# A change to a kernel

A Trainium2 kernel in raw Bass. Each change is traced through the code before it is run; then its result is given, and at the end why.

## The inputs

From the reference program:

~~~python
D_MODEL = 1024
BATCH = 1
SEQ = 512
DEPTH = 1
N_HEADS = 8
QK_NOPE_DIM = 64
QK_ROPE_DIM = 32
V_HEAD_DIM = 64
Q_LORA_RANK = 256
KV_LORA_RANK = 128
ATTN_WIDTH = N_HEADS * V_HEAD_DIM
CONV_WIDTH = 512
CONV_K = 3
N_BRANCH = 2
BRANCH_WIDTH = 512
D_FF = 2816
N_SUB = 3
ROPE_THETA = 10000.0
Q_BLOCK = 128
EPS = 1e-6
IN_COLS = Q_LORA_RANK + KV_LORA_RANK + QK_ROPE_DIM + 3 * CONV_WIDTH + N_BRANCH * D_MODEL
GRID_W = 64
CTX_LEN = 256
D_FOURIER = 256
FOURIER_GROUPS = 4
D_CONV = 256
CONV_WIDTH_2 = 31
N_NA_HEADS = 8
NA_HEAD_DIM = 64
D_NA = N_NA_HEADS * NA_HEAD_DIM
WIN_ROWS = 8
WIN_COLS = 16
QKV_START = D_FOURIER + 2 * D_CONV
KV_START = QKV_START + D_NA
D_IN = QKV_START + 3 * D_NA
D_MIX = D_FOURIER + D_CONV + D_NA
D_FF_2 = 4 * D_MODEL
N_MOD = 6
RMS_EPS = 1e-6
LN_EPS = 1e-5
_drawn_inputs = setup_inputs
def setup_inputs(seed=0):
    out = dict(first_inputs(seed))
    for name, value in second_inputs(seed + 1).items():
        if name != "x":
            out[name + "_2"] = value
    return out
def setup_inputs(seed=0):
    import zlib
    import numpy as np
    out = dict(_drawn_inputs(seed))
    spreads = {}
    factors = {'b_ada': 2.979,
     'q_a_norm': 8.0,
     'kv_a_norm': 8.0,
     'q_norm_nope': 8.0,
     'k_norm_nope': 8.0,
     'q_norm_rope': 8.0,
     'k_norm_rope': 8.0,
     'norm1_g_2': 4.511,
     'conv_dw_b_2': 30.781,
     'conv_norm_g_2': 20.909,
     'conv_norm_b_2': 49.707,
     'conv_pw_b_2': 44.007,
     'na_rpb_2': 8.0,
     'norm2_g_2': 3.664}
    for name, (base, spread) in spreads.items():
        noise = np.random.default_rng([zlib.crc32(name.encode()), seed]).standard_normal(out[name].shape)
        drawn = base * np.exp(spread * noise) if base else spread * noise
        out[name] = __import__('jax').numpy.asarray(drawn.astype(out[name].dtype))
    for name, factor in factors.items():
        out[name] = (out[name] * factor).astype(out[name].dtype)
    return out
~~~

## The kernel

This version passes the check below. Parts that the changes do not touch are left out, as marked.

~~~python
import numpy as np
import concourse.bass as bass
from concourse import mybir
from contextlib import ExitStack, contextmanager
F32 = mybir.dt.float32
F32R = mybir.dt.float32r
I32 = mybir.dt.int32
ALU = mybir.AluOpType
ACT = mybir.ActivationFunctionType
AX = mybir.AxisListType
P = 128
D = 1024
KC = D // P
S = 512
TT = S // P
CTX = 256
FF = 2816
# ... lines 18 to 20 left out
DQ = DN + DR
# ... lines 22 to 35 left out
DH = 64
# ... lines 37 to 40 left out
RING = 4
LEAD = 3
STRIP = KC * P
GEM = 256
GEM_RING = 4
# ... lines 46 to 48 left out
U_FFN0 = 0
# ... lines 50 to 61 left out
V_NORM, V_N1G, V_N2G, V_FIN = 0, 24, 32, 40
V_QA, V_KVA, V_DWB, V_LNG, V_LNB, V_PWB, V_CONV, V_ROWS = 48, 50, 51, 53, 55, 57, 59, 71
C_1, C_2, C_CTX = 0, 8, 16
M_2, M_CTX, M_COLS = 72, 120, 136
A_1, A_2, A_CTX, A_COLS = 0, 24, 40, 48
class Tally:
    def __init__(self, sem):
        self.sem, self.n, self.it, self.per, self.start = sem, 0, None, 0, 0
# ... lines 70 to 74 left out
    def add(self, k=1):
        self.n += k
        return self.n if self.it is None else self.it * self.per + self.n
# ... lines 78 to 88 left out
def block_pair_kernel(nc, a, out):
    with ExitStack() as ctx:
        place = [(nc.sbuf_base + 63) // 64 * 64]
        def sb(name, shape, dt=F32, over=None):
            size = int(np.prod(shape[1:])) * 4
            offset = place[0] if over is None else over
            if over is None:
                place[0] += (size + 63) // 64 * 64
            t = nc.alloc_sbuf_tensor_at(name, shape, dt, offset=offset)
            where[name] = offset
            return t
        where = {}
        X = sb("X", [P, KC * S])
        H_HI = sb("H_HI", [P, KC * S], F32R)
        H_LO = sb("H_LO", [P, KC * S], F32R)
        place[0] += 64
        COL3 = sb("COL3", [P, 2 * CK2])
        CSIL = sb("CSIL", [P, 3 * KC])
        RMS = sb("RMS", [P, 2 * TT])
        A_HI = sb("A_HI", [P, KC * S], F32R)
        A_LO = sb("A_LO", [P, KC * S], F32R)
# ... lines 110 to 112 left out
        COL1 = sb("COL1", [P, V_ROWS + 1])
        CRAW = sb("CRAW", [P, 3 * KC])
        COL2 = sb("COL2", [P, M_CTX])
        IDENT = sb("IDENT", [P, P])
        ONES = sb("ONES", [P, P])
        FLIP = sb("FLIP", [P, P])
        SUM32 = sb("SUM32", [P, 32])
        MOD = sb("MOD", [P, M_COLS])
        AMOD = sb("AMOD", [P, A_COLS])
# ... lines 122 to 125 left out
        SQ = sb("SQ", [P, 2 * S])
        UN = sb("UN", [P, 2 * S])
        NRM = sb("NRM", [P, 4 * S], over=where["SQ"])
# ... lines 129 to 132 left out
        SSUM = sb("SSUM", [P, S])
# ... lines 134 to 137 left out
        GBUF = sb("GBUF", [P, GEM_RING * KC * GEM], over=scratch)
        GACC = sb("GACC", [P, 2 * GEM], over=scratch + GEM_RING * KC * GEM * 4)
        PBUF = sb("PBUF", [P, 3 * KC * GEM], over=scratch + 35 * 1024)
# ... lines 141 to 198 left out
        RPB = sb("RPB", [P, H * SPAN_IN + 16], over=where["H_LO"] + 4 * S * 4)
        assert where["RPB"] + H * SPAN_IN * 4 + 64 <= where["COL3"]
        CSQ = sb("CSQ", [P, 2 * S], over=where["CV"])
        UC = sb("UC", [P, TT * S], over=where["SQ"])
        PT2 = sb("PT2", [P, 3 * S], over=where["RPB"])
        PROB2 = sb("PROB2", [P, 4 * S], over=where["SQ"])
        XTOK = sb("XTOK", [P, TT * D], over=where["A_HI"])
# ... lines 206 to 212 stand in the diff
        def sem(name):
            return ctx.enter_context(nc.semaphore(name))
        raw_in = [sem(f"raw_in{i}") for i in range(RING)]
        hi_ready = sem("hi_ready")
        lo_ready = sem("lo_ready")
        strip_done = sem("strip_done")
        bank_free = sem("bank_free")
        rows_in = sem("rows_in")
# ... lines 221 to 228 stand in the diff
        cols_turned = sem("cols_turned")
        cols_ready = sem("cols_ready")
        cond_in = sem("cond_in")
        cond_ready = sem("cond_ready")
        x_turned = sem("x_turned")
        x_ready = sem("x_ready")
        mod_summed = sem("mod_summed")
        sq_ready = sem("sq_ready")
        sq_used = sem("sq_used")
        stat_ready = sem("stat_ready")
        std_ready = sem("std_ready")
        diag_ready = sem("diag_ready")
        rinv_ready = sem("rinv_ready")
        un_ready = sem("un_ready")
        nhi_ready = sem("nhi_ready")
        h_ready = sem("h_ready")
# ... lines 245 to 248 left out
        pool_seq = sem("pool_seq")
# ... lines 250 to 320 left out
        def chunk(t, k, n=S):
            return t[:, bass.ds(k * n, n)]
# ... lines 323 to 334 left out
            return VW[:, half * 4 * S:(half + 1) * 4 * S].rearrange("p (t f) -> p t f", t=4)[:, :, c * P:(c + 1) * P]
        def window_bank(n):
            b = bank[4 + n % 4][:, :]
# ... lines 338 to 343 stand in the diff
        w2 = [rows_of(a["ffn_w2"][0, f]) for f in range(2)]
        w_in, w_out = rows_of(a["w_in"][0]), rows_of(a["w_out"][0])
        w_branch = rows_of(a["w_branch"][0].rearrange("g k d -> (g k) d"))
# ... lines 347 to 368 left out
        def _(sp):
            def load_strip(u, slot, src):
                dst = strip_of(RAW, slot)[:, 0:src.shape[1] * src.shape[2]]
                sp.wait_ge(lo_ready, u + 1)
                sp.dma_start(dst.rearrange("p (k n) -> p k n", k=src.shape[1]), src).then_inc(raw_in[slot], 16)
            def load_gem(slot, src):
                dst = GBUF[:, slot * KC * GEM:(slot + 1) * KC * GEM].rearrange("p (k n) -> p k n", k=KC)
                sp.dma_start(dst, src).then_inc(gem_in[slot], 16)
# ... lines 377 to 380 left out
            def load_gem_after(slot, seq, src):
                sp.wait_ge(gem_done, seq - (GEM_RING - 1))
                load_gem(slot, src)
            def load_ffn(u, f, seq, w13, w2, src):
                for part, (c0, chunks) in enumerate(FFN_PARTS):
                    ups, tile_up, downs, tile_down = GEM_PLAN[f][part]
                    per = up_turn(ups, chunks)
                    def turn(it, first=0):
                        for j in range(2 * per):
                            col = (it * per + (j // 2 + c0)) * P + (j % 2) * FF
                            if j >= first:
                                load_strip(it * 2 * per + (u + j), (u + j) % RING, w13[:, :, bass.ds(col, P)])
# ... lines 393 to 399 stand in the diff
                        with loop(sp, chunks // per) as it:
                            turn(it)
                    u, seq = u + 2 * chunks, seq + ups
                    for m in range(KC):
                        load_strip(u + m, (u + m) % RING, w2[:, c0:c0 + chunks, m * P:(m + 1) * P])
# ... lines 405 to 407 left out
                    u, seq = u + KC, seq + downs
            def rows(dst, names):
                at = 0
                for name in names:
# ... lines 412 to 414 left out
                    sp.dma_start(dst[at:at + n, :], flat.rearrange("(r p) -> r p", p=P)).then_inc(rows_in, 16)
                    at += n
            def ada(t):
# ... lines 418 to 443 stand in the diff
            sp.dma_start(FREQ[:, :], a["rope_freq"]).then_inc(head_in, 16)
            sp.dma_start(CAUSAL[:, :], a["causal"]).then_inc(head_in, 16)
            flat = a["na_rpb_2"].rearrange("a h r c -> (a h r c)")
            n, pad = H * RPB_R * RPB_C, WIN
            for to, frm, size in ((pad, 0, n), (0, 0, pad), (pad + n, n - pad, pad)):
                sp.dma_start(rpb[to:to + size], flat[frm:frm + size]).then_inc(rpb_in, 16)
            at = 0
            for name, n in (("q_norm_nope", DN), ("k_norm_nope", DN), ("q_norm_rope", DR), ("k_norm_rope", DR)):
                sp.dma_start(HEADW[:, at:at + n], a[name].to_broadcast([P, n])).then_inc(head_in, 16)
# ... lines 453 to 456 left out
            for part in (0, 2, 1):
                u = U_CONV + 4 * (0, 2, 1)[part]
                load_strips(u, 4, lambda m: w_in[:, :, i3 + part * CW + m * P:i3 + part * CW + (m + 1) * P])
                if part == 0:
                    sp.wait_ge(strip_done, U_LATENT + RING)
                    sp.dma_start(UQ[:, :].rearrange("p (k n) -> p k n", k=2), rows_of(a["w_uq"][0])).then_inc(up_in, 16)
                    sp.dma_start(UKV[:, :], a["w_ukv"][0]).then_inc(up_in, 16)
# ... lines 464 to 466 left out
            sp.wait_ge(mlo_ready, KC)
# ... lines 468 to 471 left out
            for s, col in enumerate(IN2_COLS):
                load_strip(U_IN2 + s, (U_IN2 + s) % RING, w_in2[:, :, col:col + P])
                if s == 8:
                    sp.wait_ge(strip_done, U_IN2 + 1 + RING)
# ... lines 476 to 478 left out
                    sp.dma_start(DFEAT[:, :], a["dft_feat"]).then_inc(table_in, 16)
                    sp.dma_start(MASK[:, :], a["near"].rearrange("p v k -> p (v k)")).then_inc(table_in, 16)
                    sp.dma_start(WF[:, :].rearrange("p (k n) -> p k n", k=2), rows_of(a["w_fourier_2"][0])).then_inc(table_in, 16)
                    sp.dma_start(PW[:, :].rearrange("p (k n) -> p k n", k=2), rows_of(a["conv_pw_w_2"][0])).then_inc(table_in, 16)
            load_strips(U_OUT2, RING, lambda m: w_out2[:, :, bass.ds(m * P, P)])
            sp.wait_ge(strip_done, U_OUT2 + RING)
            sp.wait_ge(rpb_in, 16 * 3)
            for r in range(ROWS):
                src = bass.AP(rpb.tensor, r * RPB_C, [[1, QC], [RPB_R * RPB_C, H], [1, SPAN_IN]])
                sp.dma_start(RPB[r * QC:(r + 1) * QC, 0:H * SPAN_IN].rearrange("p (h c) -> p h c", h=H), src).then_inc(table_in, 16)
# ... lines 489 to 493 left out
            for t in range(TT):
                sp.wait_ge(ytok_act, t + 1)
                sp.wait_ge(ytok_dve, t + 1)
                sp.dma_start(out[0, t * P:(t + 1) * P, :], YTOK[:, t * D:(t + 1) * D]).then_inc(out_done, 16)
            sp.wait_ge(out_done, 16 * TT)
        @block.gpsimd
        def _(pool):
            pool.memset(IDENT[:, :], 0.0).then_inc(pool_seq, 1)
            pool.memset(ONES[:, :], 1.0).then_inc(const_ready, 1)
# ... lines 503 to 538 stand in the diff
            pool.memset(QZ[:, :], 0.0).then_inc(zeros_ready, 1)
            for norms in range(4, 6):
                sum_squares(norms)
        @block.tensor
        def _(pe):
            def wait_strip(u):
                pe.wait_ge(lo_ready, u + (1 + RING))
                pe.wait_ge(bank_free, u + 1)
# ... lines 547 to 555 left out
            def strip(u, slot, hi, lo, chunks=KC, n=S, cols=P, each=None):
                wait_strip(u)
                for k in range(chunks):
                    if each is not None:
                        pe.wait_ge(each[0], each[1] + k + 1)
                    mm = products(bank[slot][0:cols, 0:n], slot, [(k, k)], hi, lo, n, cols,
                                  first=k == 0, last=k == chunks - 1)
                mm.then_inc(strip_done, 1)
            def strips(u0, count, hi, lo, chunks=KC, n=S, each=None):
# ... lines 565 to 575 stand in the diff
                        pe.matmul(bank[s][:, :], W_HI[:, cut], chunk(hi, k), start=k == 0, stop=False)
                        pe.matmul(bank[s][:, :], W_LO[:, cut], chunk(hi, k), start=False, stop=False)
                    pe.wait_ge(each[2], each[3] + k + 1)
                    for s, cut in zip(slots, at):
# ... lines 580 to 587 stand in the diff
            h, nhi, alo = Tally(h_ready), Tally(nhi_ready), Tally(alo_ready)
            h.n = alo.n = 2
            pe.sem_inc(strip_done, RING)
            def keep_warm(count, b=7):
                for _ in range(count):
                    pe.matmul(bank[b][:, 0:P], IDENT[:, :], ONES[:, :], start=True, stop=True)
            def stat(b=4, warm=4):
                pe.wait_ge(sq_used, sq.add(KC - 1))
                for t in range(TT):
                    pe.matmul(bank[b][:, t:t + 1], SSUM[:, t * P:(t + 1) * P], ONES[:, 0:1], start=t == 0, stop=False)
                keep_warm(warm)
                pe.wait_ge(sq_ready, sq_last.add(KC))
                for t in range(TT):
                    mm = pe.matmul(bank[b][:, t:t + 1], SQ[:, S + t * P:S + (t + 1) * P], ONES[:, 0:1], start=False, stop=t == TT - 1)
                mm.then_inc(stat_ready, 1)
            def spread(warm=4):
                keep_warm(warm)
                for t in range(TT):
                    pe.wait_ge(diag_ready, diag.add())
                    mm = pe.matmul(bank[4][:, t * P:(t + 1) * P], ONES[:, :], DIAG[:, t * P:(t + 1) * P], start=True, stop=True)
                mm.then_inc(rinv_ready, 1)
                keep_warm(2 * warm)
            def fold(c0, c1, tiles):
                pe.wait_ge(gem_done, tiles)
                for r in range(4):
                    mm = pe.matmul(bank[5][32 * r:32 * r + 32, c0:c1], SUM32[:, :],
                                   FOLDED[:, 4 * c0 + r:4 * c1:4], start=True, stop=True)
                mm.then_inc(mod_summed, 1)
            def normed():
# ... lines 617 to 626 stand in the diff
                    after_up[i]()
                    strips(u, KC, A_HI, A_LO, chunks, each=widened(chunks))
                    u += KC
                    after_down[i]()
# ... lines 631 to 660 left out
            def mixer1():
# ... lines 662 to 694 left out
                for n in range(2 * H):
                    if n >= 4:
                        pe.wait_ge((turn_act, turn_dve)[n % 2], n // 2 - 1)
                    for t in range(TT):
                        at = (t * H + n // 2) * DQ
# ... lines 700 to 740 left out
            def mixer2():
# ... lines 742 to 757 left out
                each = normed()[2:]
# ... lines 759 to 785 left out
                def over_tokens(c, tiles=range(TT)):
                    for t in tiles:
                        for i, table in enumerate((TCOS, TSIN)):
                            at = t * S + (2 * c + i) * P
# ... lines 790 to 858 left out
            def turn_back(half):
                for t in range(TT):
# ... lines 861 to 864 left out
                            pe.wait_ge(y_ready, k + 1)
                        mm = pe.transpose(bank[4 - 4 * half + t][:, k % 4 * P:(k % 4 + 1) * P],
                                          YT[:, k * S + t * P:k * S + (t + 1) * P], IDENT[:, :])
# ... lines 868 to 906 stand in the diff
            ffn(U_FFN1, [lambda: fold(64, M_2, T_ADA),
                         nothing, lambda: fold(M_2, M_CTX, T_2)], [nothing, context, nothing])
            mixer2()
            mlp()
            stat(TT - 1, warm=0)
            turn_back(1)
        @block.scalar
        def _(act):
            def split_hi(u, slot, turn):
                act.wait_ge(raw_in[slot], turn * 16 + 16)
                act.wait_ge(strip_done, u + 1)
                act.activation(strip_of(W_HI, slot), strip_of(RAW, slot), ACT.Copy).then_inc(hi_ready, 1)
# ... lines 919 to 923 left out
            std, nhi, hsum = Tally(stat_ready), Tally(nhi_ready), Tally(head_sum)
            def square(k, j):
                act.activation(SQ[:, j * S:(j + 1) * S], chunk(X, k), ACT.Square).then_inc(sq_ready, 1)
            def token_rms(b=4):
                act.wait_ge(stat_ready, std.add())
                act.activation(RMS[:, 0:TT], bank[b][:, 0:TT], ACT.Sqrt, bias=CONST[:, 0:1], scale=1.0 / D).then_inc(std_ready, 1)
            def norm(shift, between=None):
                for k in range(KC):
                    act.wait_ge(un_ready, un.add())
                    act.activation(chunk(H_HI, k), chunk(NRM, k % 4), ACT.Identity,
                                   bias=MOD[:, shift + k:shift + k + 1]).then_inc(nhi_ready, 1)
                    if between is not None and k % 2:
                        between(k // 2)
# ... lines 937 to 1041 left out
            def mixer2():
# ... lines 1043 to 1099 left out
                for c in range(2):
                    act.wait_ge(z_ready, c + 1)
                    act.activation(chunk(ACC, c), chunk(ACC, c), ACT.Silu, bias=COL1[:, V_LNB + c:V_LNB + c + 1],
                                   scale=COL1[:, V_LNG + c:V_LNG + c + 1]).then_inc(act_ready, 1)
# ... lines 1104 to 1115 left out
            def mlp():
                token_rms()
                norm(M_2 + 3 * KC)
                for part in range(MLP_PARTS):
                    u = U_MLP + 2 * KC * part
                    with loop(act, KC // RING) as it:
                        for j in range(RING):
# ... lines 1123 to 1125 left out
                                           ACT.Relu).then_inc(silu_ready, 1)
                            act.wait_ge(bank_free, it * RING + (u + j + 1 + RING))
                            act.activation(chunk(A_HI, it * RING + j), HF[:, j % 2 * S:(j % 2 + 1) * S],
                                           ACT.Copy).then_inc(ahi_ready, 1)
# ... lines 1130 to 1154 stand in the diff
                u += 2 * chunks
                down(u, KC - 1 if i == 2 else 0)
                u += KC
            mixer1()
            token_rms()
            norm(48)
            u = U_FFN1
            for i, (_, chunks) in enumerate(FFN_PARTS):
                ffn_up(u, chunks)
                u += 2 * chunks
                if i == 1:
# ... lines 1166 to 1170 left out
                    act.activation(STAT[:, 200:202], STAT[:, 200:202], ACT.Sqrt, bias=CONST[:, 0:1],
                                   scale=1.0 / D).then_inc(ctx_std, 1)
                down(u, 3 * (KC - 1) if i == 2 else 0)
                u += KC
                if i == 1:
                    for k in range(KC):
                        act.wait_ge(ctx_full, k + 1)
                        act.activation(chunk(C_HI, k, CTX), chunk(HF, k % 4, CTX), ACT.Copy).then_inc(chi_ready, 1)
# ... lines 1179 to 1187 left out
        def _(dve):
            seq = Tally(dve_seq)
            def after(ins):
                ins.then_inc(dve_seq, 1)
                dve.wait_ge(dve_seq, seq.add())
            def split_lo(u, slot):
                dve.wait_ge(hi_ready, u + 1)
                dve.tensor_tensor(strip_of(W_LO, slot), strip_of(RAW, slot), strip_of(W_HI, slot).bitcast(F32),
                                  ALU.subtract).then_inc(lo_ready, 1)
            def split_next(u0, it, j, per=RING):
                u = u0 + j + LEAD
                if not isinstance(it, int) or it * per + u < STRIPS:
                    split_lo(it * per + u, u % RING)
            silu, ahi, nhi, std = Tally(silu_ready), Tally(ahi_ready), Tally(nhi_ready), Tally(std_ready)
            hsq, hstd, rinv = Tally(head_sq), Tally(head_std), Tally(rinv_ready)
# ... lines 1203 to 1209 stand in the diff
                for k in range(KC):
                    if k < 2:
                        ins = dve.tensor_scalar(acc[k], g[:, k * GEM:(k + 1) * GEM], CSIL[:, vec + k:vec + k + 1], None, ALU.mult)
                    else:
                        dve.wait_ge(dve_seq, seq.add(0) - 1)
                        ins = dve.scalar_tensor_tensor(out=acc[k % 2], in0=g[:, k * GEM:(k + 1) * GEM],
# ... lines 1216 to 1219 left out
                dve.wait_ge(dve_seq, seq.add(0))
                after(dve.tensor_tensor(acc[0], acc[0], acc[1], ALU.add))
                after(dve.transpose(GTURN[:, :], acc[0]))
                return dve.tensor_reduce(FOLDED[:, bass.ds(at * FOLD, FOLD)],
                                         GTURN[:, :].rearrange("p (b i) -> p b i", i=32), AX.X, ALU.add)
            def gem_step(slot, seq_no, vec, at, also=None):
                dve.wait_ge(gem_in[slot], gem_of[slot].add(16))
                if not isinstance(seq_no, int) or seq_no:
                    dve.wait_ge(gem_done, seq_no)
# ... lines 1229 to 1235 stand in the diff
                after(dve.tensor_tensor(MOD[:, c0:c1], bank[5][:, c0:c1], COL2[:, bias:bias + c1 - c0], ALU.add))
            def factors(dst, scale, weight):
                return dve.scalar_tensor_tensor(out=AMOD[:, dst:dst + KC], in0=MOD[:, scale:scale + KC], scalar=1.0,
                                                in1=COL1[:, weight:weight + KC], op0=ALU.add, op1=ALU.mult)
            def half_gate(i):
                return dve.tensor_scalar(GHALF[:, i * KC:(i + 1) * KC], MOD[:, i * 24 + 16:i * 24 + 24], 0.5, None, ALU.mult)
            def token_factors():
                dve.wait_ge(std_ready, std.add())
                after(dve.reciprocal(RMS[:, TT:], RMS[:, 0:TT]))
                for t in range(TT):
                    dve.tensor_scalar(DIAG[:, t * P:(t + 1) * P], IDENT[:, :], RMS[:, TT + t:TT + t + 1], None,
                                      ALU.mult).then_inc(diag_ready, 1)
            def norm(factor, shift, between=None):
                dve.wait_ge(rinv_ready, rinv.add())
                start = h_own.n
                def normed(k):
                    if k >= 4:
                        dve.wait_ge(h_ready, start + k - 3)
                    dve.scalar_tensor_tensor(out=chunk(NRM, k % 4), in0=chunk(X, k), scalar=AMOD[:, factor + k:factor + k + 1],
                                             in1=bank[4][:, :], op0=ALU.mult, op1=ALU.mult).then_inc(un_ready, 1)
                normed(0)
                normed(1)
                for k in range(KC):
                    dve.wait_ge(nhi_ready, nhi.add())
                    dve.scalar_tensor_tensor(out=chunk(H_LO, k), in0=chunk(NRM, k % 4), scalar=MOD[:, shift + k:shift + k + 1],
                                             in1=chunk(H_HI, k).bitcast(F32), op0=ALU.add, op1=ALU.subtract).then_inc(h_ready, 1)
                    h_own.add()
                    if k + 2 < KC:
                        normed(k + 2)
                    if between is not None and k % 2:
                        between(k // 2)
# ... lines 1267 to 1286 left out
            def down(u0, gate, gate0, seq_no=0, vec=None, tile=None, gem_at=()):
                def turn(it, strips):
                    for j in strips:
                        split_next(u0, it, j)
                        dve.wait_ge(strip_done, it * RING + (u0 + j + 1 + RING))
                        dve.scalar_tensor_tensor(out=chunk(X, it * RING + j), in0=bank[(u0 + j) % RING][:, :],
                                                 scalar=gate[:, bass.ds(it * RING + (gate0 + j), 1)],
                                                 in1=chunk(X, it * RING + j), op0=ALU.mult, op1=ALU.add).then_inc(bank_free, 1)
                        if u0 + KC == STRIPS:
                            dve.wait_ge(bank_free, u0 + j + 1 + RING)
                            dve.tensor_scalar(chunk(YT, j), chunk(X, j), COL1[:, V_FIN + j:V_FIN + j + 1], None,
                                              ALU.mult).then_inc(y_ready, 1)
                        if j in gem_at:
                            g = gem_at.index(j)
                            gem_step(g, seq_no + g, vec, tile(0, g))
# ... lines 1302 to 1306 left out
            def ffn(u, f, seq_no, vec, gate0, also, after_up, after_down):
                for part, (_, chunks) in enumerate(FFN_PARTS):
                    ups, tile_up, downs, tile_down = GEM_PLAN[f][part]
                    ffn_up(u, chunks, ups, seq_no, vec, tile_up, also)
                    after_up[part]()
                    u, seq_no = u + 2 * chunks, seq_no + ups
                    down(u, GHALF, gate0, seq_no, vec, tile_down, GEM_AFTER if downs else ())
                    after_down[part]()
                    u, seq_no = u + KC, seq_no + downs
# ... lines 1316 to 1467 left out
            def mixer2():
# ... lines 1469 to 1538 left out
                def outputs():
                    for i, m in enumerate((2, 3, 0, 1)):
                        dve.wait_ge(mix_hi, i + 1)
                        lo, hi = chunk(A_LO, m), chunk(A_HI, m).bitcast(F32)
# ... lines 1543 to 1574 left out
            def nothing():
# ... lines 1576 to 1590 left out
            def context_rms():
                dve.wait_ge(ctx_std, 1)
                after(dve.reciprocal(STAT[:, 204:206], STAT[:, 200:202]))
                for j in range(2):
                    dve.tensor_scalar(CTOK[:, j * D:(j + 1) * D], CTOK[:, j * D:(j + 1) * D], STAT[:, 204 + j:205 + j], None,
                                      ALU.mult).then_inc(ctx_ready, 1)
            def context():
                mod_columns(M_CTX, M_COLS, M_2)
                dve.sem_inc(ctx_mod, 1)
                after(factors(A_CTX, M_CTX + KC, V_N1G))
                for k in range(KC + 1):
                    if k < KC:
# ... lines 1603 to 1605 left out
                        dve.tensor_scalar(chunk(HF, k % 4, CTX), bank[(4, 6, 7, 5)[k // 2]][:, k % 2 * CTX:(k % 2 + 1) * CTX],
                                          AMOD[:, A_CTX + k:A_CTX + k + 1], MOD[:, M_CTX + k:M_CTX + k + 1],
                                          ALU.mult, ALU.add).then_inc(ctx_full, 1)
                    if k >= 1:
                        dve.wait_ge(chi_ready, k)
                        dve.tensor_tensor(chunk(C_LO, k - 1, CTX), chunk(HF, (k - 1) % 4, CTX),
                                          chunk(C_HI, k - 1, CTX).bitcast(F32), ALU.subtract).then_inc(clo_ready, 1)
# ... lines 1613 to 1629 stand in the diff
            norm(A_1 + 2 * KC, 48)
            ffn(U_FFN1, 1, T_ADA, C_2, 2 * KC, C_CTX, [last_gate, context_rms, second_modulation], [nothing, context, nothing])
            mixer2()
            mlp()
            dve.wait_ge(std_ready, std.add())
            after(dve.reciprocal(RMS[:, TT:], RMS[:, 0:TT]))
            dve.sem_inc(y_scaled, 1)
            for t in range(TT):
                dve.wait_ge(y_turned, TT + t + 1)
                dve.tensor_scalar(YTOK[:, t * D + S:(t + 1) * D], bank[t][:, :], RMS[:, TT + t:TT + t + 1],
                                  None, ALU.mult).then_inc(ytok_dve, 1)
# ... lines 1641 to 1645 left out
def constants():
    f = 1.0 / np.float32(10000) ** (np.arange(0, DR, 2, dtype=np.float32) / np.float32(DR))
    feat = np.arange(DH)
    turn = 2 * np.pi * np.outer(feat, feat) / DH
    two = np.kron(np.eye(2), np.cos(turn)), np.kron(np.eye(2), np.sin(turn))
    tok = np.arange(S)
    turn = 2 * np.pi * (np.outer(tok, tok) % S) / S
# ... lines 1653 to 1679 left out
~~~

## The check

Each version is built for the chip and then run in the instruction-level simulator with its race detector on. The run must end, and the outputs must be finite and agree with the reference within bounds. A version can fail by a data race, a semaphore race, a deadlock, NaN or inf, wrong values, a read of memory that it has not written, or a refusal by the build. The simulator fills memory that was never written with NaN and refuses most reads of bytes that still belong to an earlier tile.

## Change 1, to the kernel above

~~~diff
--- before.py
+++ after.py
@@ -206,7 +206,9 @@
         ROWS1 = sb("ROWS1", [V_ROWS, P], over=where["A_LO"])
         ROWS2 = sb("ROWS2", [M_CTX, P], over=where["A_LO"] + 512)
         ROWS3 = sb("ROWS3", [2 * CK2, P], over=where["A_LO"] + 1024)
-        GROW = sb("GROW", [1, 3 * GEM], over=where["A_LO"] + 2048)
+        GROW = sb("GROW", [P, 4 * GEM], over=where["A_LO"] + 2048)
+        CWIDE = sb("CWIDE", [P, KC * 32], over=where["A_LO"] + 6144)
+        PBUF3 = sb("PBUF3", [P, KC * GEM], over=where["A_LO"] + 8192)
         YT = sb("YT", [P, KC * S], over=where["H_HI"])
         YTOK = sb("YTOK", [P, TT * D], over=where["A_HI"])
         bank = [ctx.enter_context(nc.psum_tensor(f"bank{i}", [P, S], F32)) for i in range(8)]
@@ -221,8 +223,9 @@
         x_in = sem("x_in")
         gem_in = [sem(f"gem_in{i}") for i in range(GEM_RING)]
         gem_done = sem("gem_done")
-        pe_gem_in = [sem(f"pe_gem_in{i}") for i in range(3)]
-        pe_gem_done = sem("pe_gem_done")
+        pe_gem_in = [sem(f"pe_gem_in{i}") for i in range(4)]
+        cwide_zero = sem("cwide_zero")
+        cwide_ready = sem("cwide_ready")
         grow_ready = sem("grow_ready")
         ident_ready = sem("ident_ready")
         const_ready = sem("const_ready")
@@ -338,6 +341,15 @@
             return b if n >= 8 else b.rearrange("p (t f) -> p t f", t=4)
         def strip_of(t, slot):
             return t[:, slot * STRIP:(slot + 1) * STRIP]
+        def first_tile(n):
+            if n < GEM_RING:
+                return GBUF[:, n * KC * GEM:(n + 1) * KC * GEM]
+            if n < GEM_RING + 3:
+                return PBUF[:, (n - GEM_RING) * KC * GEM:(n - GEM_RING + 1) * KC * GEM]
+            return PBUF3[:, :]
+        first_in = gem_in + pe_gem_in
+        def of_pair(t, p):
+            return t[:, 0:2 * KC].rearrange("p (s k) -> p s k", s=2)[:, :, 2 * p:2 * p + 2]
         def rows_of(w):
             return w.rearrange("(k p) n -> p k n", p=P)
         w13 = [rows_of(a["ffn_w13"][0, f]) for f in range(2)]
@@ -393,7 +405,7 @@
                             if ups and j % 2 and j // 2 < GEM_RING:
                                 load_gem_after(j // 2, it * GEM_RING + (seq + j // 2), src(tile_up(it, j // 2)))
                     if u == U_FFN0:
-                        turn(0, LEAD)
+                        turn(0, RING)
                         for it in range(1, chunks // per):
                             turn(it)
                     else:
@@ -418,26 +430,22 @@
                 return w_ada[:, :, bass.ds(t * GEM, GEM)]
             def ada2(t):
                 return ada_2[:, :, bass.ds((t - T_ADA) * GEM, GEM)]
+            for i in range(TT):
+                sp.dma_start(XTOK[:, i * D:(i + 1) * D], a["x"][0, i * P:(i + 1) * P, :]).then_inc(x_in, 16)
             with nc.allow_non_contiguous_dma(reason="1024 numbers, 8 to a partition"):
                 for i, name in enumerate(("c", "c_2", "c_ctx_2")):
                     v = a[name] if len(a[name].shape) > 1 else a[name].unsqueeze(0)
                     sp.dma_start(CRAW[:, i * KC:(i + 1) * KC], v.rearrange("a (k p) -> p (a k)", p=P)).then_inc(cond_in, 16)
-            for t in range(GEM_RING):
-                load_gem(t, ada(t))
-                if t == 1:
+            for n in range(2 * TT):
+                sp.dma_start(first_tile(n).rearrange("p (k n) -> p k n", k=KC), ada(n // 2 + n % 2 * TT)).then_inc(first_in[n], 16)
+                if n == 1:
                     rows(ROWS1, ["norm_w", "norm1_g_2", "norm2_g_2", "final_norm_g_2", "q_a_norm", "kv_a_norm", "conv_dw_b_2",
                                  "conv_norm_g_2", "conv_norm_b_2", "conv_pw_b_2", "conv_w"])
                     rows(ROWS2, ["b_ada", "ada_b_2"])
                     rows(ROWS3, ["conv_dw_w_2"])
-                    for i in range(TT):
-                        sp.dma_start(XTOK[:, i * D:(i + 1) * D], a["x"][0, i * P:(i + 1) * P, :]).then_inc(x_in, 16)
-                else:
-                    i = (0, None, 1, 2)[t]
-                    sp.dma_start(PBUF[:, i * KC * GEM:(i + 1) * KC * GEM].rearrange("p (k n) -> p k n", k=KC),
-                                 ada(5 + i)).then_inc(pe_gem_in[i], 16)
-            load_gem_after(0, GEM_RING, ada(GEM_RING))
-            for j in range(LEAD):
-                load_strip(U_FFN0 + j, j, w13[0][:, :, j // 2 * P + j % 2 * FF:j // 2 * P + j % 2 * FF + P])
+                    for j in range(LEAD):
+                        load_strip(U_FFN0 + j, j, w13[0][:, :, j // 2 * P + j % 2 * FF:j // 2 * P + j % 2 * FF + P])
+            load_strip(U_FFN0 + LEAD, LEAD, w13[0][:, :, P + FF:2 * P + FF])
             load_ffn(U_FFN0, 0, 8, w13[0], w2[0], ada)
             with nc.allow_non_contiguous_dma(reason="512 positions, one to a partition"):
                 sp.dma_start(POS[:, :], a["positions"].rearrange("a (t p) -> p (a t)", p=P)).then_inc(head_in, 16)
@@ -503,36 +511,34 @@
             pool.memset(CONST[:, 0:1], EPS).then_inc(const_ready, 1)
             pool.memset(CONST[:, 1:2], LN_EPS).then_inc(const_ready, 1)
             pool.memset(RPB[:, H * SPAN_IN:], 0.0)
-            pool.memset(SSUM[:, :], 0.0).then_inc(pool_seq, 1)
+            pool.memset(CWIDE[:, :], 0.0).then_inc(cwide_zero, 1)
             pool.wait_ge(pool_seq, 1)
             pool.affine_select(out=IDENT[:, :], in_=IDENT[:, :], compare_op=ALU.not_equal, fill=1.0, base=0,
                                pattern=[[-1, P]], channel_multiplier=1).then_inc(ident_ready, 1)
             pool.wait_ge(ident_ready, 1)
             pool.tensor_tensor(SUM32[:, :], IDENT[:, 0:32], IDENT[:, 32:64], ALU.add).then_inc(pool_seq, 1)
             for i in (2, 3):
-                pool.wait_ge(pool_seq, i + 1)
+                pool.wait_ge(pool_seq, i)
                 pool.tensor_tensor(SUM32[:, :], SUM32[:, :], IDENT[:, 32 * i:32 * i + 32], ALU.add).then_inc(pool_seq, 1)
-            pool.wait_ge(pool_seq, 5)
+            pool.wait_ge(pool_seq, 4)
             pool.sem_inc(const_ready, 1)
             pool.memset(FLIP[:, :], 0.0).then_inc(pool_seq, 1)
-            pool.wait_ge(pool_seq, 6)
+            pool.wait_ge(pool_seq, 5)
             pool.affine_select(out=FLIP[:, :], in_=FLIP[:, :], compare_op=ALU.not_equal, fill=1.0, base=1 - P,
                                pattern=[[1, P]], channel_multiplier=1).then_inc(flip_ready, 1)
             sq, seq = Tally(sq_ready), Tally(pool_seq)
-            seq.n = 6
+            seq.n = 5
+            sq.n = KC
             def sum_squares(clear):
-                if clear:
-                    pool.wait_ge(stat_ready, clear)
-                    pool.memset(SSUM[:, :], 0.0).then_inc(pool_seq, 1)
-                    seq.add()
-                pool.wait_ge(pool_seq, seq.n)
+                pool.wait_ge(stat_ready, clear)
+                pool.memset(SSUM[:, :], 0.0).then_inc(pool_seq, 1)
+                pool.wait_ge(pool_seq, seq.add())
                 for k in range(KC - 1):
                     pool.wait_ge(sq_ready, sq.add())
                     pool.tensor_tensor(SSUM[:, :], SSUM[:, :], SQ[:, k % 2 * S:(k % 2 + 1) * S], ALU.add).then_inc(pool_seq, 1)
                     pool.wait_ge(pool_seq, seq.add())
                     pool.sem_inc(sq_used, 1)
                 sq.add()
-            sum_squares(0)
             for norms in range(1, 4):
                 sum_squares(norms)
             pool.wait_ge(stat_ready, 4)
@@ -565,11 +571,14 @@
                 with loop(pe, count // RING) as it:
                     for j in range(RING):
                         strip(it * RING + (u0 + j), (u0 + j) % RING, hi, lo, chunks, n, each=each if j == 0 else None)
-            def first_strips(u0, hi, lo, each):
-                for j in range(LEAD):
-                    wait_strip(u0 + j)
+            def first_strips(u0, hi, lo, each, before={}):
                 slots = [(u0 + j) % RING for j in range(LEAD)]
                 for k in range(KC):
+                    if k in before:
+                        before[k]()
+                    if k == 0:
+                        for j in range(LEAD):
+                            wait_strip(u0 + j)
                     at = [slice(s * STRIP + k * P, s * STRIP + (k + 1) * P) for s in slots]
                     pe.wait_ge(each[0], each[1] + k + 1)
                     for s, cut in zip(slots, at):
@@ -580,8 +589,8 @@
                         mm = pe.matmul(bank[s][:, :], W_HI[:, cut], chunk(lo, k), start=False, stop=k == KC - 1)
                         if k == KC - 1:
                             mm.then_inc(strip_done, 1)
-            def new_strips(u0, count, hi, lo, each):
-                first_strips(u0, hi, lo, each)
+            def new_strips(u0, count, hi, lo, each, before={}):
+                first_strips(u0, hi, lo, each, before)
                 strip(u0 + LEAD, (u0 + LEAD) % RING, hi, lo)
                 strips(u0 + RING, count - RING, hi, lo)
             sq, sq_last, diag = Tally(sq_used), Tally(sq_ready), Tally(diag_ready)
@@ -617,10 +626,10 @@
                 return nhi_ready, nhi.add(KC) - KC, h_ready, h.add(KC) - KC
             def widened(chunks):
                 return alo_ready, alo.add(chunks) - chunks
-            def ffn(u, after_up, after_down):
+            def ffn(u, after_up, after_down, before={}):
                 for i, (_, chunks) in enumerate(FFN_PARTS):
                     if i == 0:
-                        new_strips(u, 2 * chunks, H_HI, H_LO, normed())
+                        new_strips(u, 2 * chunks, H_HI, H_LO, normed(), before)
                     else:
                         strips(u, 2 * chunks, H_HI, H_LO)
                     u += 2 * chunks
@@ -868,39 +877,48 @@
                     mm.then_inc(y_turned, 1)
             def nothing():
                 pass
-            def modulate(i):
-                pe.wait_ge(pe_gem_in[i], 16)
-                for k in range(KC):
-                    mm = pe.matmul(bank[(6, 7, 5)[i]][0:1, 0:GEM], CSIL[:, C_1 + k:C_1 + k + 1],
-                                   PBUF[:, (i * KC + k) * GEM:(i * KC + k + 1) * GEM], start=k == 0, stop=k == KC - 1)
-                mm.then_inc(pe_gem_done, 1)
+            def modulate(p):
+                for i in range(2):
+                    pe.wait_ge(first_in[2 * p + i], 16)
+                    tile = first_tile(2 * p + i)
+                    for k in range(KC):
+                        g = k % 4
+                        mm = pe.matmul(bank[6 + p % 2][32 * g:32 * g + 32, i * GEM:(i + 1) * GEM], CWIDE[:, 32 * k:32 * k + 32],
+                                       tile[:, k * GEM:(k + 1) * GEM], start=k < 4, stop=k >= 4)
+                    mm.then_inc(gem_done, 1)
+            def turn_modulation(p):
+                pe.wait_ge(grow_ready, p + 1)
+                for i in range(2):
+                    for c in range(2):
+                        at = (p % 2 * 2 + i) * GEM + c * P
+                        mm = pe.matmul(bank[5][:, i * KC + 2 * p + c:i * KC + 2 * p + c + 1], GROW[:, at:at + P], ONES[:, 0:1],
+                                       start=True, stop=True)
+                mm.then_inc(mod_summed, 1)
             pe.wait_ge(ident_ready, 1)
-            pe.wait_ge(cond_ready, 1)
-            modulate(0)
             pe.wait_ge(x_in, 16 * TT)
             for k in range(KC):
                 if k >= RING:
                     pe.wait_ge(x_ready, k - RING + 1)
+                    pe.wait_ge(sq_ready, k - RING + 1)
                 for t in range(TT):
                     mm = pe.transpose(bank[k % RING][:, t * P:(t + 1) * P], XTOK[:, t * D + k * P:t * D + (k + 1) * P],
                                       IDENT[:, :])
                 mm.then_inc(x_turned, 1)
-            modulate(1)
+            pe.wait_ge(cwide_ready, 1)
+            modulate(0)
             pe.wait_ge(const_ready, 4)
-            stat(warm=0)
             pe.wait_ge(x_ready, KC)
+            pe.wait_ge(sq_ready, KC)
             pe.wait_ge(rows_in, 16 * 14)
             for b, rows, dst in ((0, ROWS1, V_ROWS), (1, ROWS2, M_CTX), (2, ROWS3, 2 * CK2)):
                 pe.transpose(bank[b][:, 0:dst], rows[:, :], IDENT[0:dst, 0:dst]).then_inc(cols_turned, 1)
-            modulate(2)
-            spread(warm=0)
-            pe.wait_ge(grow_ready, 3)
-            for c in range(3 * GEM // P):
-                pe.matmul(bank[5][:, 10 + c:11 + c], GROW[0:1, c * P:(c + 1) * P], ONES[0:1, 0:1], start=True, stop=True)
-            fold(0, 10, 5)
-            keep_warm(8)
+            stat(warm=0)
+            turn_modulation(0)
+            spread()
             ffn(U_FFN0, [lambda: fold(16, 24, 12),
-                         nothing, lambda: fold(24, 64, 32)], [nothing] * 3)
+                         nothing, lambda: fold(24, 64, 32)], [nothing] * 3,
+                {0: lambda: modulate(1), 1: lambda: turn_modulation(1), 2: lambda: modulate(2),
+                 3: lambda: turn_modulation(2), 4: lambda: modulate(3), 5: lambda: turn_modulation(3)})
             mixer1()
             stat()
             spread()
@@ -1130,25 +1148,28 @@
                     down(u + KC, 5 * (KC - 1) if part == MLP_PARTS - 1 else 0)
             act.wait_ge(cond_in, 16 * 3)
             act.activation(CSIL[:, :], CRAW[:, :], ACT.Silu).then_inc(cond_ready, 1)
+            act.wait_ge(cwide_zero, 1)
+            act.activation(CWIDE[:, :].rearrange("p (k i) -> p k i", i=32)[:, :, 0], CRAW[:, 0:KC], ACT.Silu).then_inc(cwide_ready, 1)
             for k in range(KC):
                 act.wait_ge(x_turned, k + 1)
-                act.activation(chunk(X, k), bank[k % RING][:, :], ACT.Copy).then_inc(x_ready, 1)
-                act.wait_ge(x_ready, k + 1)
                 if k >= 2:
                     act.wait_ge(sq_used, k - 1)
-                square(k, k % 2)
-            token_rms()
+                act.activation(SQ[:, k % 2 * S:(k % 2 + 1) * S], bank[k % RING][:, :], ACT.Square).then_inc(sq_ready, 1)
+            def first_rows(p):
+                act.wait_ge(gem_done, 2 * p + 2)
+                if p >= 2:
+                    act.wait_ge(mod_summed, p - 1)
+                act.activation(GROW[:, p % 2 * 2 * GEM:(p % 2 + 1) * 2 * GEM], bank[6 + p % 2][:, :], ACT.Copy).then_inc(grow_ready, 1)
+            first_rows(0)
             for i, (dst, b) in enumerate(((COL1[:, 0:V_ROWS], 0), (COL2[:, :], 1), (COL3[:, :], 2))):
                 act.wait_ge(cols_turned, i + 1)
                 act.activation(dst, bank[b][:, 0:dst.shape[1]], ACT.Copy).then_inc(cols_ready, 1)
             act.sem_inc(bank_free, RING)
+            token_rms()
             for u in range(LEAD):
                 act.wait_ge(raw_in[u], 16)
                 act.activation(strip_of(W_HI, u), strip_of(RAW, u), ACT.Copy).then_inc(hi_ready, 1)
-            for i in range(3):
-                act.wait_ge(pe_gem_done, i + 1)
-                act.activation(GROW[:, i * GEM:(i + 1) * GEM], bank[(6, 7, 5)[i]][0:1, 0:GEM], ACT.Copy).then_inc(grow_ready, 1)
-            norm(0)
+            norm(0, lambda p: first_rows(p + 1) if p < 3 else None)
             u = U_FFN0
             for i, (_, chunks) in enumerate(FFN_PARTS):
                 ffn_up(u, chunks)
@@ -1203,7 +1224,12 @@
             gem_seq = KC + 2
             h_own, alo_own = Tally(h_ready), Tally(alo_ready)
             h_own.n = alo_own.n = 2
+            for k in range(KC):
+                nhi.add()
+                h_own.add()
             gem_of = [Tally(gem_in[i]) for i in range(GEM_RING)]
+            for t in gem_of:
+                t.add(16)
             def gem_tile(slot, vec, at):
                 g = GBUF[:, slot * KC * GEM:(slot + 1) * KC * GEM]
                 acc = GACC[:, 0:GEM], GACC[:, GEM:]
@@ -1229,7 +1255,7 @@
                 if also is not None:
                     after(gem_tile(slot, also, at + (T_2 - T_ADA)))
                 gem_tile(slot, vec, at).then_inc(gem_done, 1)
-            summed = [0]
+            summed = [4]
             def mod_columns(c0, c1, bias):
                 summed[0] += 1
                 dve.wait_ge(mod_summed, summed[0])
@@ -1613,17 +1639,36 @@
             dve.sem_inc(lo_ready, RING)
             dve.sem_inc(h_ready, 2)
             dve.sem_inc(alo_ready, 2)
-            dve.wait_ge(cond_ready, 1)
-            for t in range(5):
-                gem_step(t % GEM_RING, t, C_1, t)
+            for k in range(KC):
+                dve.wait_ge(x_turned, k + 1)
+                dve.tensor_copy(chunk(X, k), bank[k % RING][:, :]).then_inc(x_ready, 1)
+                if 1 <= k < KC - 1:
+                    dve.wait_ge(sq_ready, k + 1)
+                    lhs = SQ[:, 0:S] if k == 1 else SSUM[:, :]
+                    after(dve.tensor_tensor(SSUM[:, :], lhs, SQ[:, k % 2 * S:(k % 2 + 1) * S], ALU.add))
+                    dve.sem_inc(sq_used, 2 if k == 1 else 1)
+            dve.wait_ge(x_ready, KC)
             token_factors()
             for u in range(LEAD):
                 split_lo(u, u)
-            dve.wait_ge(cols_ready, 2)
-            mod_columns(0, 16, 0)
-            after(factors(A_1, KC, V_NORM))
-            dve.sem_inc(gem_done, 3)
-            norm(A_1, 0)
+            dve.wait_ge(cols_ready, 3)
+            dve.wait_ge(cond_ready, 1)
+            for p in range(4):
+                dve.wait_ge(mod_summed, p + 1)
+                after(dve.tensor_tensor(of_pair(MOD, p), of_pair(bank[5], p), of_pair(COL2, p), ALU.add))
+                after(dve.scalar_tensor_tensor(out=AMOD[:, A_1 + 2 * p:A_1 + 2 * p + 2], in0=MOD[:, KC + 2 * p:KC + 2 * p + 2], scalar=1.0,
+                                               in1=COL1[:, V_NORM + 2 * p:V_NORM + 2 * p + 2], op0=ALU.add, op1=ALU.mult))
+                if p == 0:
+                    dve.wait_ge(rinv_ready, rinv.add())
+                for k in (2 * p, 2 * p + 1):
+                    if k >= 4:
+                        dve.wait_ge(h_ready, 2 + k - 3)
+                    dve.scalar_tensor_tensor(out=chunk(NRM, k % 4), in0=chunk(X, k), scalar=AMOD[:, A_1 + k:A_1 + k + 1],
+                                             in1=bank[4][:, :], op0=ALU.mult, op1=ALU.mult).then_inc(un_ready, 1)
+                for k in (2 * p, 2 * p + 1):
+                    dve.wait_ge(nhi_ready, k + 1)
+                    dve.scalar_tensor_tensor(out=chunk(H_LO, k), in0=chunk(NRM, k % 4), scalar=MOD[:, k:k + 1],
+                                             in1=chunk(H_HI, k).bitcast(F32), op0=ALU.add, op1=ALU.subtract).then_inc(h_ready, 1)
             ffn(U_FFN0, 0, 8, C_1, 0, None, [first_gate, nothing, mixer_modulation], [nothing] * 3)
             mixer1()
             token_factors()
~~~

### Trace

1. Hunks in order.
- GROW becomes [P, 1024] at A_LO+2048. CWIDE [P, 256] lands at A_LO+6144 and PBUF3 [P, 2048] at A_LO+8192.
- Semaphores: `pe_gem_in` grows to 4, `cwide_zero` and `cwide_ready` are new, and `pe_gem_done` goes.
- Helpers `first_tile`, `first_in` and `of_pair` are added.
- SP: x is loaded first, then eight ada tiles, and strip 3 early; `turn(0, RING)`.
- Pool: the SSUM memset and `sum_squares(0)` go, and pool_seq values are renumbered.
- PE: `first_strips` takes `before`; `modulate` and `turn_modulation` use banks 5, 6 and 7.
- ACT: squares come straight from banks 0-3, plus `first_rows`.
- DVE: copies X, sums squares, and has a pairwise first norm; `summed=[4]`, gem_of starts at 16.

2. Space. A_LO is 8·512·4 = 16384 bytes. GROW spans 2048-6144, CWIDE 6144-7168 and PBUF3 8192-16384, which ends exactly at the limit. ROWS3 at 1024 is 512 bytes wide. Nothing overlaps. A_LO's own first writer is the FFN widening, which needs a finished first strip. That strip's `strip_done` is issued at k=7, after `turn_modulation(3)` at k=5. The Trainium skill's TensorE page says matmuls complete in program order, so every GROW, CWIDE and PBUF3 read is over.

3. Tile numbering. n=2p+i loads `ada(n // 2 + n % 2 * TT)` = ada(p+4i), columns 2p+8i+c in units of 128. `turn_modulation` writes bank 5 column `i * KC + 2 * p + c`, the same number. For p=3, i=1, c=1 that is column 15. `of_pair` picks 2p, 2p+1, 8+2p and 9+2p, which match.

4. Modulation arithmetic. CWIDE column 32k holds silu(c) chunk k, and the other 31 are zero from Pool's memset, ordered by `cwide_zero`. Quadrant g receives k=g with start, then k=g+4. Does the i=1 start spoil i=0? It clears written bits, not data, and i=0 has finished accumulating. GROW thus has all 128 rows written, and multiplying by `ONES[:, 0:1]` sums the four quadrant rows. The values are right.

5. Bank 5 reuse. `turn_modulation(1)` runs at before[1], after k=0 has waited for h_ready 3. DVE raises that after its pair-0 read of bank 5. `turn_modulation(2)` follows k=2 (pair 1), and (3) follows k=4 (pair 2). All are ordered.

6. Banks 6 and 7. modulate(2) rewrites bank 6 after PE waited grow_ready 1, and modulate(3) rewrites bank 7 after grow_ready 2. `keep_warm` writes bank 7 in `spread`, before modulate(1) on the same queue. GROW slot 0 is rewritten by first_rows(2) after mod_summed 1, and slot 1 by first_rows(3) after mod_summed 2.

7. Could the chain deadlock? PE: modulate(0), stat, turn(0), spread, modulate(1), k=0, turn(1), k=1, modulate(2), k=2, turn(2) and so on. ACT does first_rows(0), columns, token_rms, three splits, then norm k=0,1, first_rows(1). That last needs gem_done 4, given in before[0]. turn(1) needs grow_ready 2, which follows nhi 2, produced from pair 0. Pair 1 needs mod_summed 2. Last trip: turn(3) needs grow_ready 4, after ACT's k=5 and gem_done 8 from before[4]. Pair 3 then gets mod_summed 4. It closes.

8. SP. Strip 3 uses columns P+FF to 2P+FF, equal to j=3 in `turn`, and waits lo_ready 4, supplied by `dve.sem_inc(lo_ready, RING)`. At j=1 the gem load waits gem_done 8−3=5, met by modulate(2), which needs only strips 0-2; their loads were issued earlier. GBUF's four tiles were finished at gem_done 4. j=3 and j=5 wait 6 and 7. DVE's first `gem_step` then waits gem_in 32, matching gem_of's 16 start, and gem_done 8, now all from PE. So gem_done counts from PE and DVE cannot mix before 8.

9. Squares. DVE at k=1 forms SQ0+SQ1 and adds 2 to sq_used; k=2..6 add one each, total 7. ACT at k=2 waits 1, at k=4 waits 3 (SQ0 of k=2 consumed), and at k=7 waits 6 (SQ1 of k=5 consumed). Chunk 7 stays in SQ slot 1 for `stat`, which waits 7 and 8. SSUM's first write is the k=1 sum, with no read before it. NRM over SQ is written only after rinv_ready, hence after stat.

10. Pool counts. IDENT memset 1, SUM32 2, 3, 4, FLIP memset 5; waits are 1, 2, 3, 4, 5 and `seq.n = 5`. `sq.n = KC` stands for the eight skipped squares. `sum_squares(1)` clears SSUM after stat_ready 1. Good.

11. Banks 0-3 at the start: is anything unordered there? DVE runs `tensor_copy(chunk(X, k), bank[k % RING])` and ACT runs Square on the same bank, both released by x_turned k+1, with no edge between them. Both only read. PE's rewrite at k≥4 waits both x_ready and sq_ready, k−3, and the row transposes wait both at 8. So every write is ordered against both readers. The Trainium skill's PSUM page counts ScalarE-read beside VectorE-read on one bank and quadrant as a collision on silicon, giving wrong data. That is a real exposure: on the chip it would be met from k=0. Whether the simulator's detector reports two reads is not shown by any printed line; a race over contents needs a writer, and none is unordered.

12. DVE norm. `after` waits finish MOD and AMOD before use. COL1 and COL2 follow cols_ready 3. NRM slot reuse at k=4 waits h_ready 3 and the earlier nhi waits, and at k=7 waits 6. H_LO's h_ready total is 2+8, matching h_own and nhi advanced by eight. The next `fold` raises mod_summed to 5, and `summed` 4+1 = 5.

13. Operands. Pair views have three dims, one PSUM input each, equal quadrant starts. CWIDE's 32-column output starts at partitions 0, 32, 64 and 96, all legal column tiles. The `before[0]` call precedes `wait_strip`, which still precedes any strip's write to banks 0-2.

14. Weighing. Counts, values, reuse and waits all close. The one open exposure is the pair of unordered reads of banks 0-3 in step 11, which would come first as a bank conflict if reads are counted. The riskiest new write is PE's reuse of those banks, closed by `pe.wait_ge(sq_ready, k - RING + 1)`. The forecast is a pass, with a bank conflict as the main alternative.

Verdict before the run: it passes the check (chance of passing: 62 in 100).

### Result

The version failed with a data race.

~~~text
PsumBankConflict: PSUM bank conflict (core 0): Activation READ(bank0) and the earlier DVE READ(bank0) both use PSUM bank 0, partitions 0-31, and nothing orders them: the earlier instruction is DVE instruction #1 and engine Activation is only synchronized with DVE instructions through #0.
Prior Instruction I-10216 : DVE TensorCopy wait:S[x_turned]>=1 out=[dt.float32@X_49_set:[[4096, 128], [1, 512]]] in=[dt.float32@bank0_set:[[512, 128], [1, 512]]]  update:S[x_ready]++1
Current Instruction I-7897 : ACT Activation wait:S[x_turned]>=1 out=[dt.float32@SQ_73_set:[[1024, 128], [1, 512]]] in=[dt.float32@bank0_set:[[512, 128], [1, 512]], 0, 1, 0] func=ActivationFunctionType.Square  update:S[sq_ready]++1
~~~

## Trying a fix

Step 11 found this fault: the message's ACT Square and DVE TensorCopy read bank 0, partitions 0-31, both behind x_turned 1. The same pair recurs on every chunk. One engine must follow the other; x_ready already marks each copy, so ACT can wait for it.

~~~diff
--- before.py
+++ after.py
@@ -1155,4 +1155,5 @@
                 if k >= 2:
                     act.wait_ge(sq_used, k - 1)
+                act.wait_ge(x_ready, k + 1)
                 act.activation(SQ[:, k % 2 * S:(k % 2 + 1) * S], bank[k % RING][:, :], ACT.Square).then_inc(sq_ready, 1)
             def first_rows(p):
~~~

Each Square now follows the copy from its own bank, for all eight chunks. DVE increments x_ready before it waits on sq_ready for that chunk, so no cycle forms, and no count changes. PE still waits for both readers before rewriting a bank. Banks 5, 6 and 7 recount as ordered. The remaining risk is a later fault that the early stop hid, in the left-out lines or the new pairwise norm. Chance of passing: 77 in 100.

The patched version passed the check.

The run confirms that one wait per chunk clears the conflict and that no further fault shows; the patched version was not run on a chip. It cures the fault: on each bank ACT's read now follows DVE's copy. The two reads of one chunk can no longer overlap, while the squares still come straight from the banks. The earlier wait on `x_turned` in that loop is now implied. A wait in DVE on `sq_ready` before each copy, in place of this one, would also order the pair; both waits together would deadlock.

## Why change 1 failed

The deciding rule stands in the Trainium skill's PSUM page: two different engines on one bank and quadrant at once collide, reads against reads included. Before the change only ACT read these banks while x was being turned: it copied to X, waited on `x_ready`, then squared from X. A chip would be harmed when the reads overlap: the page measured error 1004 and mostly wrong reader data. This kernel was not run there.

The trace in hindsight. Step 11 found the exact pair and then set it against two sentences that are true of the contents but do not make the pair safe: "Both only read" and "a race over contents needs a writer, and none is unordered." It treated the check as a race over bytes, although the PSUM hazard is access to a bank and quadrant by two engines in the same cycle, whichever way they go. The step itself cited the page that says so, and then set it aside because no printed line showed the detector reporting two reads. That page's rule, together with the absence of any wait between the two instructions, was enough to forecast the fault.

Step 14 carried the error on: it kept the pair of reads as the one open exposure, yet forecast a pass. It also named PE's reuse of the banks as the riskiest new write, while the waits on both `x_ready` and `sq_ready` order the writer behind the readers and do nothing between the readers. The patched version passed with one wait between the readers and every count unchanged, so no second fault lay behind this one in the check.

To carry over. When a change makes ScalarE and VectorE both read a PSUM bank, look for an order between the two reads themselves, by one wait or a chain of waits; two unordered reads of one bank and quadrant are a conflict, and waits that hold back the next TensorE write do not order them.
